# A change to a kernel

A Trainium2 kernel in raw Bass. Each change is traced through the code before it is run; then its result is given, and at the end why.

## The inputs

From the reference program:

~~~python
D_MODEL = 1024
BATCH = 1
SEQ = 512
DEPTH = 1
MLA_HEADS = 8
MLA_NOPE = 64
MLA_ROPE = 32
MLA_V = 64
MLA_Q_LORA = 512
MLA_KV_LORA = 256
DIL_HEADS = 8
DIL_HEAD_DIM = 64
DIL_PATTERNS = ((128, 1), (512, 4), (2048, 16))
DIL_WIDTH = DIL_HEADS * DIL_HEAD_DIM
MIX_WIDTH = MLA_HEADS * MLA_V + DIL_WIDTH
IN_COLS = MLA_Q_LORA + MLA_KV_LORA + MLA_ROPE + 3 * DIL_WIDTH
SPLITS = (MLA_Q_LORA,
          MLA_Q_LORA + MLA_KV_LORA,
          MLA_Q_LORA + MLA_KV_LORA + MLA_ROPE,
          MLA_Q_LORA + MLA_KV_LORA + MLA_ROPE + DIL_WIDTH,
          MLA_Q_LORA + MLA_KV_LORA + MLA_ROPE + 2 * DIL_WIDTH)
D_FF = 2816
CONV_WIDTH = 3
ROPE_THETA = 10000.0
EPS = 1e-6
Q_BLOCK = 128
NEG_INF = -1e30
DEPTH_2 = 2
MIX_WIDTH_2 = D_MODEL
DA_WIDTH = MIX_WIDTH_2 // 2
SC_WIDTH = MIX_WIDTH_2 // 4
LRU_WIDTH = MIX_WIDTH_2 - DA_WIDTH - SC_WIDTH
DA_HEAD_DIM = 64
DA_HEADS = DA_WIDTH // (2 * DA_HEAD_DIM)
NUM_BUCKETS = 32
MAX_DISTANCE = 128
SUBLN_EPS = 1e-5
SC_KERNEL = 3
def setup_inputs(seed=0):
    out = dict(first_inputs(seed))
    for name, value in second_inputs(seed + 1).items():
        if name != "x":
            out[name + "_2"] = value
    return out
def setup_inputs(seed=0):
    import zlib
    import numpy as np
    out = dict(_drawn_inputs(seed))
    spreads = {}
    factors = {'g_mix_norm': 5.883,
     'g_q_lat': 8.0,
     'g_kv_lat': 3.434,
     'g_mla_q_nope': 8.0,
     'g_mla_q_pe': 8.0,
     'g_mla_k_nope': 8.0,
     'g_mla_k_pe': 8.0,
     'g_dil_q': 8.0,
     'g_dil_k': 8.0,
     'b_conv': 4.054,
     'ffn1_norm_2': 4.244,
     'lam_k1_2': 5.199,
     'lam_k2_2': 8.0,
     'subln_gain_2': 20.081,
     'lru_conv_b_2': 113.392,
     'lru_ba_2': 200.0,
     'lru_bx_2': 200.0,
     'ffn2_norm_2': 6.284,
     'final_norm_2': 20.871,
     'lru_wa_2': 28.008,
     'lru_lambda_2': 25.312,
     'lru_conv_w_2': 8.0,
     'lru_wx_2': 8.0}
    for name, (base, spread) in spreads.items():
        noise = np.random.default_rng([zlib.crc32(name.encode()), seed]).standard_normal(out[name].shape)
        drawn = base * np.exp(spread * noise) if base else spread * noise
        out[name] = __import__('jax').numpy.asarray(drawn.astype(out[name].dtype))
    for name, factor in factors.items():
        out[name] = (out[name] * factor).astype(out[name].dtype)
    return out
~~~

## The kernel

This version passes the check below. Parts that the changes do not touch are left out, as marked.

~~~python
from contextlib import ExitStack
import math
import numpy as np
import concourse.bass as bass
from concourse import mybir
from concourse.alu_op_type import AluOpType as ALU
ACT = mybir.ActivationFunctionType
F32 = mybir.dt.float32
F32R = mybir.dt.float32r
I32 = mybir.dt.int32
P = 128
S = 512
D = 1024
DT = D // P
# ... lines 15 to 42 left out
UNIT = {name: n for n, name in enumerate(UNITS)}
# ... lines 44 to 56 left out
AT = {name: v for v, name in enumerate(STREAM)}
# ... lines 58 to 67 left out
STORED = {name: v for v, name in enumerate(stored_order())}
U_ALL = len(STORED)
def column_plan():
    at, n = {}, 0
    for name, w in (("c", 8), ("b_ada", 48), ("g_mix", 8), ("g_q_lat", 4), ("g_kv_lat", 2), ("g_q", 1),
                    ("g_k", 1), ("g_dq", 1), ("g_dk", 1), ("g_ffn", 8), ("w_conv0", 44), ("w_conv1", 44),
                    ("w_conv2", 44), ("b_conv", 44), ("final", 8), ("ffn1_0", 8), ("freq_dil", 1), ("freq_mla", 1)):
        at[name] = n
# ... lines 76 to 78 left out
    at, n = {}, 0
# ... lines 80 to 82 left out
        at[name] = n
        n += w
    return at, n
COL, NCOL = column_plan()
LCOL, NLCOL = layer_plan()
CONST = {name: n * P for n, name in enumerate(("ident", "ones", "perm64", "permq"))}
QAT = {3: (0, 0, 0), 2: (1, 0, 512), 0: (1, 384, 896), 1: (2, 0, 1024)}
KAT = {0: (0, 0, 0), 1: (1, 0, 512), 3: (1, 384, 896), 2: (2, 0, 1024)}
Q_ORDER = (3, 2, 0, 1)
MAP_AT = {(0, 3): (0, 0), (1, 3): (1, 0), (0, 1): (2, 0),
          (0, 2): (0, 0), (1, 1): (2, 0), (1, 2): (1, 0), (0, 0): (0, 384), (1, 0): (1, 384)}
MAP_STEP = (((0, 3), (1, 3), (0, 1)), ((0, 2), (1, 1), (1, 2), (0, 0), (1, 0)))
MAP_ROWS = {(0, 0): ((3, 1), slice(1, 4, 2)), (0, 1): ((3,), slice(3, 4)), (1, 0): ((2, 0), slice(0, 3, 2)), (1, 1): ((1, 2, 0), slice(0, 3))}
TWO_AT = {(0, 3): (0, 0), (1, 3): (1, 0), (0, 1): (2, 0), (1, 1): (5, 0),
          (0, 2): (0, 0), (1, 2): (1, 0), (0, 0): (0, 384), (1, 0): (1, 384)}
# ... lines 98 to 103 stand in the diff
C3 = TWO_PI - C1 - C2
MAGIC = 1.5 * 2 ** 23
LOG_EXP = "natural_log_exp_and_others"
SUB_EPS = 1e-5
class Signals:
    def __init__(self, nc, ctx):
        self.nc, self.ctx = nc, ctx
        self.sems, self.count, self.value, self.built = {}, {}, {}, False
    def inc(self, kind, *step, by=1):
        if kind not in self.sems:
            self.sems[kind] = self.ctx.enter_context(self.nc.semaphore("s_" + kind))
        self.count[kind] = self.count.get(kind, 0) + by
        if self.built:
            assert self.value[step] == (kind, self.count[kind]), (kind, step)
        else:
            assert step not in self.value, step
            self.value[step] = (kind, self.count[kind])
        return self.sems[kind], by
    def land(self, kind, *step):
        return self.inc(kind, *step, by=16)
    def at(self, *step):
        if not self.built:
            return None, 0
        kind, v = self.value[step]
        return self.sems[kind], v
# ... lines 129 to 133 left out
def build(nc, wstream, ada_in, x_in, pos_in, cols_in, layer_in, const_in, strip_in, bucket_in, rel_in, lru_in, y_out):
    scratch = nc.dram_tensor("bias_by_distance", (8, 640), F32, kind="Internal").ap()
    strips_dram = nc.dram_tensor("bias_strips", (8, P, S), F32, kind="Internal").ap()
    with ExitStack() as ctx:
        sig = Signals(nc, ctx)
        inc, land, at = sig.inc, sig.land, sig.at
# ... lines 140 to 172 left out
        sq = [place(f"sq{s}", [P, S]) for s in range(2)]
        sum_hi, sum_lo = (place(name, [P, S], F32R, at_sq + n * S * 4) for n, name in enumerate(("sum_hi", "sum_lo")))
# ... lines 175 to 177 left out
        rstd = place("rstd", [P, S])
        stat = [place(f"stat{s}", [P, 16]) for s in range(4)]
        ps = ctx.enter_context(nc.psum_tensor("ps", [P, 8, S], F32))
# ... lines 181 to 191 left out
        sin_dil, cos_dq, cos_dk = (region(name, 29 + n, [P, S]) for n, name in enumerate(("sin_dil", "cos_dq", "cos_dk")))
        strip_row = region("strip_row", 32, [P, S])
        kv_hi, kv_lo = region("kv_hi", 33, [P, 2, S], F32R), region("kv_lo", 35, [P, 2, S], F32R)
        angles = [region("angle_dil", 34, [P, S]), region("angle_mla", 35, [P, S])]
        pos_i, rel = region("pos_i", 36, [1, S], I32), region("rel", 33, [32, 8])
        sin_mla, cos_q, cos_k = (region(name, 37 + n, [P, S]) for n, name in enumerate(("sin_mla", "cos_q", "cos_k")))
        onehot, dist = region("onehot", 38, [32, 2 * 640]), region("dist", 25, [8, 640])
        E = [region(f"E{s}", 33 + 2.5 * s, [P, PACKED]) for s in range(2)]
        PT, vtok = region("PT", 38, [P, PACKED]), region("vtok", 40.5, [P, 4, P])
        E_pair = {p: E if p % 2 else [region(f"EX{p}{e}", 24 + 2.5 * e, [P, PACKED]) for e in range(2)] for p in range(4, 8)}
        PT_pair = (PT, region("PT_odd", 29, [P, PACKED]))
        seed_of = {"q": region("seed_q", 40, [P, S]), "kv": rstd, "z": region("seed_z", 21, [P, S])}
        r_of = {"q": region("r_q", 40, [P, S], F32R), "kv": place("r_kv", [P, S], F32R, at_rstd), "z": region("r_z", 21, [P, S], F32R)}
        rows, rows_4 = region("rows", 41.5, [P, 16 * 64], F32R), region("rows_4", 24, [P, 9 * 32], F32R)
        otok1, newton = region("otok1", 8, [P, S]), region("newton", 23, [P, S])
# ... lines 207 to 212 stand in the diff
            return up_hi if u == N_UP else whi[u % 2]
        def lo_of(u):
            return up_lo if u == N_UP else wlo[u % 2]
        def by_heads(w):
            return w[:].rearrange("p b n -> p (b n)").rearrange("p (k e n) -> p k e n", k=2, e=2)
        def of_heads(w):
            return w[:].rearrange("p b n -> p (b n)").rearrange("p (k h e d) -> p k h e d", k=2, h=8, e=2)
        SEL_Z, SEL_P, SEL_PE, SEL_LQ, SEL_LKV, ROW_R, ROW_ONE = 0, 34, 66, 98, 130, 162, 178
        QUARTER = {"pe": 2} | {("qp", j): j for j in range(2)} | {(kind, j): j for kind in ("qn", "kn") for j in range(4)} | {("z", j): j % 4 for j in range(8)}
        STATS_AFTER = {("qn", 0): ("pe", ("qn", 0)), ("qp", 0): (("qn", 1), ("qp", 0)), ("qn", 3): (("qn", 2), ("qn", 3)), ("qp", 1): (("qp", 1),),
                       ("kn", 1): (("kn", 0), ("kn", 1)), ("kn", 3): (("kn", 2), ("kn", 3))}
        TURN_GAIN = own[:, 4:6]
        TOKEN_RMS = own[:, 12:16]
        KV_EPS, Q_EPS, LOW_ROW = own[:, 1:2], own[:, 2:3], own[:, 6:7]
        def acc(a):
            return (sq if a >= 20 else tmp[2:4])[BY_DVE.index(a) % 2]
# ... lines 229 to 245 left out
        def C(name, w=P):
            return const[:, CONST[name]:CONST[name] + w]
        def col(name, j=0):
            return cols[:, COL[name] + j:COL[name] + j + 1]
        def lcol(l, name, j=0):
            return lc[l][:, LCOL[name] + j:LCOL[name] + j + 1]
        def bank(b, m=P, n=S, lo=0):
            return ps[lo:lo + m, b, 0:n]
# ... lines 254 to 258 left out
        SQUARES = (sq[0], sq[1], tmp[2], tmp[3])
        def ffn_scale(f, j):
            return mod[:, 40 + j:41 + j] if f == "c" else 0.5
        def ffn_gain(f, j):
            if f == "c":
                return col("ffn1_0", j)
# ... lines 265 to 298 left out
        def pe_program(pe):
# ... lines 300 to 310 left out
                        hi, lo = parts(kt)
                        ins = mm3(bank(banks[m]), u % 2, kt * 2 + m, P, hi, lo, kt == order[0], kt == order[-1], (hi_of(u), lo_of(u)))
                ins.then_inc(*inc("unit", "unit", u))
            def a_parts(kt):
                return ahi[:, kt, :], alo[:, kt, :]
            def total(b, key):
                pe.matmul(bank(b), C("ones"), rstd[:], start=True, stop=True).then_inc(*inc("total", "total", key))
            def total_halves(b, key):
                pe.wait_ge(*at("ones_r"))
                pe.wait_ge(*at("sum_lo", key))
                pe.matmul(bank(b), ones_r[:], sum_hi[:], start=True, stop=False)
                pe.matmul(bank(b), ones_r[:], sum_lo[:], start=False, stop=True).then_inc(*inc("total", "total", key))
            def total_last(key, last):
# ... lines 324 to 329 stand in the diff
                k = EARLY.index(a)
                pe.wait_ge(*at("early", a))
                if k >= 2:
                    pe.wait_ge(*at("ada_copy", EARLY[k - 2]))
                for kt in range(DT):
                    g = 32 * (kt % 4)
                    ins = pe.matmul(ps[g:g + 32, ROW_BANK[k % 2], 0:2 * P], c32[:, kt, :], early[:, a, 2 * kt:2 * kt + 2, :].rearrange("p b n -> p (b n)"),
                                    start=(kt < 4), stop=(kt >= 4))
                ins.then_inc(*inc("ada_rows", "ada_rows", a))
            def ada_columns(a):
                k = EARLY.index(a)
                pe.wait_ge(*at("ada_copy", a))
# ... lines 342 to 346 left out
            def warm(n):
                for _ in range(n):
                    pe.matmul(bank(7), C("ones"), x[:, 0, :], start=True, stop=True)
# ... lines 350 to 357 left out
            def ada_sums(a, b):
                pe.wait_ge(*at("ada_sum", a))
                for m in range(2):
                    ins = pe.transpose(ps[:, b, P * m:P * (m + 1)], acc(a)[:, P * m:P * (m + 1)], C("ident"))
# ... lines 362 to 365 left out
            pe.matmul(bank(1), C("ones")[0:1, :], tmp[1][0:1, :], start=True, stop=True).then_inc(*inc("pos", "pos"))
            ada_rows(4)
            pe.wait_ge(*at("x_added", DT - 1))
            total(3, "x")
# ... lines 370 to 394 left out
            for l in range(LAYERS):
                pe.wait_ge(*at("lam_products", l))
                ins = pe.matmul(ps[:, 1, 2 * l:2 * l + 2], C("ones")[0:64, :], lsmall[l][0:64, 0:2], start=True, stop=True)
# ... lines 398 to 404 left out
            def lat_sum(kind, j):
                pe.wait_ge(*at("lat_sq", kind, j))
                b, w = (3, SEL_LQ) if kind == "q" else (2, SEL_LKV)
                for g in range(4):
                    ins = pe.matmul(ps[32 * g:32 * g + 32, b, :], sel[:, w:w + 32], sq[j % 2][:], start=(j == 0), stop=False)
# ... lines 410 to 412 left out
            pe.wait_ge(*at("rstd", "x"))
# ... lines 414 to 421 left out
            def product(t):
# ... lines 423 to 446 left out
                for n, (wh, wl, hi, lo) in enumerate(blocks):
# ... lines 448 to 451 left out
            def statistics(*tiles):
# ... lines 453 to 456 left out
                for t in tiles:
# ... lines 458 to 460 left out
                    pe.matmul(ps[g:g + 32, b, :], sel[0:k, w:w + 32], sq[NORMED.index(t) % 2][0:k, :], start=first, stop=last).then_inc(*inc("stat", "stat", t))
# ... lines 462 to 472 left out
            def scale(t, b, *free):
                for step in free:
                    pe.wait_ge(*at(*step))
                if t == "rms":
                    pe.wait_ge(*at("r", "kv"))
                    for j in range(4):
                        ins = pe.matmul(ps[:, b, j:j + 1], r_of["kv"][:, P * j:P * (j + 1)].bitcast(F32), rows[:, 512:513].bitcast(F32), start=True, stop=True)
                elif t == "pe":
                    pe.wait_ge(*at("r", "q"))
                    ins = pe.matmul(bank(b, 96), rows_4[:, 192:288], r_of["q"][:], start=True, stop=True)
                elif t[0] == "qn":
                    ins = pe.matmul(bank(b), rows[:, P * t[1]:P * t[1] + P], r_of["q"][:], start=True, stop=True)
                elif t[0] == "qp":
                    ins = pe.matmul(bank(b), rows_4[:, P * t[1]:P * t[1] + P], r_of["q"][:], start=True, stop=True)
                elif t[0] == "kn":
                    pe.wait_ge(*at("r", "kv"))
                    ins = pe.matmul(bank(b), rows[:, P * t[1]:P * t[1] + P], r_of["kv"][:], start=True, stop=True)
                else:
                    pe.wait_ge(*at("r", "z"))
                    ins = pe.matmul(bank(b), rows[:, P * t[1]:P * t[1] + P], r_of["z"][:], start=True, stop=True)
                ins.then_inc(*inc("scale", "scale", t))
# ... lines 494 to 518 left out
            def head_values(h, *free):
# ... lines 520 to 525 left out
                for j in range(4):
                    ins = pe.transpose(ps[:, 4, P * j:P * (j + 1)], src[:, P * j:P * (j + 1)], C("ident"))
                ins.then_inc(*inc("values", "values", h))
            def head_turn(h, banks):
                maps = E[h % 2] if h < 8 else E_pair[h // 2][h % 2]
                pe.wait_ge(*(at("exp", h) if h < 8 else at("norm", h)))
                for b in banks:
# ... lines 533 to 538 left out
                    for j in range(4):
                        if KAT[j][0] == b:
                            for i in range(j, 4):
                                src, to = QAT[i][2] + P * j, KAT[j][1] + P * (i - j)
                                ins = pe.transpose(ps[:, (3, 4, 3)[b], to:to + P], maps[:, src:src + P], C("ident"))
# ... lines 544 to 568 left out
            def pair_features(p):
                pe.wait_ge(*at("otok", p))
                for i in range(4):
                    ins = pe.transpose(ps[:, 5, P * i:P * (i + 1)], otok1[:, P * i:P * (i + 1)], C("ident"))
# ... lines 573 to 587 left out
            for n, t in enumerate(PROJECTED):
# ... lines 589 to 740 left out
            def feed_forward(f, a_key, before, root):
                for i in range(HALF):
# ... lines 743 to 751 left out
                    if i == 0 and root:
# ... lines 753 to 784 left out
            def layer(l):
# ... lines 786 to 794 left out
                def quarter(n):
# ... lines 796 to 799 left out
                    if n == 0:
                        pe.wait_ge(*at("rstd", f"in2{l}"))
# ... lines 802 to 825 left out
                def values(h, *free):
# ... lines 827 to 829 left out
                    for j in range(4):
                        ins = pe.transpose(ps[:, 4, P * j:P * (j + 1)], z2[:, 8 + h, P * j:P * (j + 1)], C("ident"))
                    ins.then_inc(*inc("values", "values2", l, h))
                def turn(h, banks, *free):
                    for step in free:
                        pe.wait_ge(*at(*step))
                    for b in banks:
                        pe.wait_ge(*(at("turned2", l, h, 0) if b == 2 else at("prob2", l, h)))
                        for j in range(4):
                            if KAT[j][0] == b:
                                for i in range(j, 4):
                                    src, to = QAT[i][2] + P * j, KAT[j][1] + P * (i - j)
                                    ins = pe.transpose(ps[:, (3, 4, 3)[b], to:to + P], EE[h % 2][0][:, src:src + P], C("ident"))
# ... lines 843 to 856 left out
                def features(h):
                    pe.wait_ge(*at("otok", l, h))
                    for i in range(4):
                        ins = pe.transpose(ps[:, 5, P * i:P * (i + 1)], otok[:, P * i:P * (i + 1)], C("ident"))
# ... lines 861 to 968 left out
            total_last("end", "x_21")
        def act_program(act):
# ... lines 971 to 977 left out
            def root(b, key):
                if key != "x":
                    act.preload_act_table_set(LOG_EXP)
                act.wait_ge(*at("total", key))
                act.activation(rstd[:], bank(b), ACT.Ln, bias=EPS if key == "x" else 0.0, scale=1.0 / D).then_inc(*inc("total_read", "mean_log", key))
                act.wait_ge(*at("mean_log", key))
                act.activation(rstd[:], rstd[:], ACT.Exp, scale=-0.5).then_inc(*inc("total_read", "total_read", key))
            def halves(key):
                if key == "10":
                    act.activation(ones_r[:], C("ones"), ACT.Copy).then_inc(*inc("ones_r", "ones_r"))
                act.wait_ge(*at("added", key, DT - 1))
                act.activation(sum_hi[:], rstd[:], ACT.Copy).then_inc(*inc("sum_hi", "sum_hi", key))
            def residual(name, gain, sum_key, banks_done, j0=0):
                for m in range(2 if gain else 0):
                    j = j0 + m
                    act.wait_ge(*at(name, j))
                    if gain:
                        if j == 0 and banks_done:
                            act.wait_ge(*at(*banks_done))
# ... lines 997 to 1002 stand in the diff
            def unscaled(j):
                act.wait_ge(*at("x_wo", j))
                act.wait_ge(*at("gain", 1))
                if j == 4:
                    act.wait_ge(*at("unit", N_WO + 3))
                act.activation(ahi[:, j, :], x[:, j, :], ACT.Copy, scale=gcol[:, 8 + j:9 + j]).then_inc(*inc("a_hi", "a_hi", "conv0", j))
            def modulated(key, g, sh):
                for j in range(DT):
                    if j == 6:
                        act.wait_ge(*at("sh_mm"))
                        act.activation(FIRST_SHIFT, ps[:, 4, 0:2], ACT.Copy).then_inc(*inc("first_shift", "first_shift"))
# ... lines 1014 to 1018 left out
            act.dma_start(cols[:], cols_in).then_inc(*land("d_cols", "cols"))
            act.dma_start(pos_i[:], pos_in).then_inc(*land("d_pos", "pos_i"))
            act.dma_start(const[:, 0:2 * P], const_in[:, 0:2 * P]).then_inc(*land("d_const", "const"))
            act.dma_start(const[:, 2 * P:4 * P], const_in[:, 4 * P:6 * P]).then_inc(*land("d_perm", "perm"))
            for l in range(LAYERS):
                act.dma_start(lc[l][:], layer_in[l]).then_inc(*land("d_lc", "lc", l))
            act.dma_start(rel[:], rel_in).then_inc(*land("d_hot", "rel"))
            act.dma_start(onehot[:], bucket_in[0:32, 0:1280]).then_inc(*land("d_hot", "onehot"))
# ... lines 1027 to 1031 left out
            act.preload_act_table_set(LOG_EXP)
            def own_gain(n, i):
                name, lo, w = (("g_q", 0, 64), ("g_q", 64, 32), ("g_k", 0, 64), ("freq_mla", 64, 32))[n]
                return act.activation(gains[w * i:w * i + w, n:n + 1], col(name)[lo:lo + w], ACT.Copy)
            OWN_GAIN = ((3, 0), (3, 2), (1, 0), (1, 2), (0, 0), (2, 0))
            for j in range(2, DT):
# ... lines 1038 to 1041 left out
                act.activation(SQUARES[j % 4][:], x[:, j, :], ACT.Square).then_inc(*inc("x_sq", "x_sq", "x", j))
# ... lines 1043 to 1051 left out
            def split_half(u, e):
                act.wait_ge(*at("raw", AT[UNITS[u]]))
                w = slice(8 * e, 8 * e + 8)
# ... lines 1055 to 1060 left out
            root(3, "x")
# ... lines 1062 to 1084 left out
            act.dma_start(strip_row[:], strip_in[0]).then_inc(*land("d_strip", "strip", 0))
            for l in range(LAYERS):
                act.dma_start(bd[l][:], lru_in[l]).then_inc(*land("d_bd", "bd", l))
            for l in range(LAYERS):
# ... lines 1089 to 1092 left out
                act.activation(a[:, 8:10], a[:, 8:10], ACT.Exp, scale=-1.0).then_inc(*inc("decay_act", "decay_e", l))
            act.wait_ge(*at("lam_sum"))
            for l in range(LAYERS):
                ins = act.activation(lsmall[l][:, 2:4], ps[:, 1, 2 * l:2 * l + 2], ACT.Exp)
            ins.then_inc(*inc("decay_act", "lam_exp"))
            for l in range(LAYERS):
                a = lsmall[l]
                act.wait_ge(*at("decay_1", l))
                act.activation(a[:, 12:14], a[:, 10:12], ACT.Ln).then_inc(*inc("decay_act", "decay_ln", l))
            act.wait_ge(*at("perm"))
            for name, by, gain in (("k", "permq", "g_k"),):
                act.activation(turn_by[name][:], C(by), ACT.Copy, scale=col(gain))
            act.wait_ge(*at("own_clear"))
            act.activation(tmp[3][:, 0:64].rearrange("p (g n) -> p g n", g=4), C("ident").rearrange("p (g n) -> p g n", g=4)[:, :, 16:32], ACT.Copy, scale=-1.0,
                           accum_out=LOW_ROW).then_inc(*inc("low_row", "low_row"))
            act.wait_ge(*at("turn_clear"))
            for i in range(4):
                ins = act.activation(turn_by["q"][32 * i:32 * i + 32, 32 * i:32 * i + 32], C("permq")[64:96, 64:96], ACT.Copy, scale=col("g_q")[64:96])
            ins.then_inc(*inc("turn_by", "turn_by"))
            def latent(kind, j, b, hi, gain, u=None):
                if u is not None:
                    act.wait_ge(*at("unit", u))
                act.activation(hi[:, j, :], bank(b), ACT.Copy, scale=col(gain, j)).then_inc(*inc("lat_hi", "lat_hi", kind, j))
                if j >= 2 or kind == "kv":
                    act.wait_ge(*at("lat_sum", "q", j - 2 if kind == "q" else j + 2))
                act.activation(sq[j % 2][:], bank(b), ACT.Square).then_inc(*inc("lat_sq", "lat_sq", kind, j))
# ... lines 1119 to 1121 left out
            for n, (cos, sin) in enumerate(((cos_dq, sin_dil), (cos_q, sin_mla))):
# ... lines 1123 to 1130 left out
            def split_queries(g):
# ... lines 1132 to 1134 left out
                for n, (a, b, lo, w) in enumerate(QUERY_PARTS):
# ... lines 1136 to 1140 left out
            act.preload_act_table_set(LOG_EXP)
            def squares(t, rows, b):
# ... lines 1143 to 1147 left out
                act.activation(sq[n % 2][0:rows, :], bank(b, rows), ACT.Square).then_inc(*inc("tile", "tile", t))
# ... lines 1149 to 1165 left out
            def z_move(j, b, quarters=range(4)):
# ... lines 1167 to 1171 left out
                for r in quarters:
                    w, to = slice(32 * r, 32 * r + 32), 32 * (r ^ 1)
# ... lines 1174 to 1180 left out
            def head_seed(kind, b, bias):
# ... lines 1182 to 1184 left out
                act.activation(out[:], bank(b), ACT.Ln, bias=bias).then_inc(*inc("head_seed", "head_log", kind))
                act.wait_ge(*at("head_log", kind))
                act.activation(out[:], out[:], ACT.Exp, scale=-0.5).then_inc(*inc("head_seed", "head_seed", kind))
# ... lines 1188 to 1209 left out
            def head_exp(h):
                act.wait_ge(*at("top", h))
                st, e = stat[h % 2], E[h % 2]
                for i in Q_ORDER:
                    w = slice(QAT[i][2], QAT[i][2] + P * (i + 1))
                    ins = act.activation(e[:, w], e[:, w], ACT.Exp, bias=st[:, 4 + i:5 + i], accum_out=st[:, 8 + i:9 + i])
# ... lines 1216 to 1242 left out
            def pair_exp(p, step):
                act.wait_ge(*at("pair_top", p, step))
                for e in range(2):
                    st, maps = stat_pair(p, e), E_pair[p][e]
                    for i in MAP_ROWS[step, e][0]:
                        w = slice(QAT[i][2], QAT[i][2] + P * (i + 1))
                        ins = act.activation(maps[:, w], maps[:, w], ACT.Exp, bias=st[:, 4 + i:5 + i], accum_out=st[:, 8 + i:9 + i])
# ... lines 1250 to 1312 left out
            root(6, "wo")
# ... lines 1314 to 1316 left out
            def convolved(f, i, m, off):
# ... lines 1318 to 1330 left out
                act.activation(tmp[b][:], first_gate[m][:] if i == 0 and off == 0 else bank(b), ACT.Identity, bias=col("b_conv", j), scale=col("w_conv2", j))\
                    .then_inc(*inc("conv_1", "conv_1", f, i, off, m))
            def feed_forward(f, sum_key, gain, root_key=None):
                for i in range(HALF):
# ... lines 1335 to 1339 left out
                    if i == 0 and root_key:
                        root(6, root_key)
# ... lines 1342 to 1356 left out
                for c in range(4):
# ... lines 1358 to 1361 left out
                    residual("x_" + f, gain, sum_key, None, 2 * c)
            feed_forward("c", "10", lambda j: ffn_gain("c", j))
            def layer(l):
# ... lines 1365 to 1368 left out
                root(6, f"in2{l}")
                act.preload_act_table_set(LOG_EXP)
# ... lines 1371 to 1377 left out
                def exp(h, step):
                    act.wait_ge(*at("top2", l, h, step))
                    for m in range(2):
                        st, e = stat[2 * (h % 2) + m], EE[h % 2][m]
                        for i in TWO_ROWS[step][0]:
                            w = slice(QAT[i][2], QAT[i][2] + P * (i + 1))
                            ins = act.activation(e[:, w], e[:, w], ACT.Exp, bias=st[:, 4 + i:5 + i], accum_out=st[:, 8 + i:9 + i])
# ... lines 1385 to 1397 left out
                def sub_square(h):
# ... lines 1399 to 1401 left out
                    for i in range(4):
                        ins = act.activation(sq[0][:, P * i:P * (i + 1)], ps[:, 5, P * i:P * (i + 1)], ACT.Square, accum_out=tiny(h, SUM)[:, i:i + 1])
                    ins.then_inc(*inc("sub_sq", "sub_sq", l, h))
                def sub_seed(h):
                    act.wait_ge(*at("sub_mean", l, h))
                    act.activation(tiny(h, LOG), tiny(h, MEAN), ACT.Ln, scale=1.0 / P).then_inc(*inc("sub_seed", "sub_log", l, h))
                    act.wait_ge(*at("sub_log", l, h))
                    act.activation(tiny(h, SEED), tiny(h, LOG), ACT.Exp, scale=-0.5).then_inc(*inc("sub_seed", "sub_seed", l, h))
# ... lines 1410 to 1421 left out
                def lru_gates(f):
# ... lines 1423 to 1430 left out
                    act.preload_act_table_set(LOG_EXP)
                    act.activation(W[3][:], W[1][:], ACT.Exp, scale=nsp).then_inc(*inc("tanh", "tanh", l, f))
                def lru_sqrt(f):
# ... lines 1434 to 1436 left out
                    act.preload_act_table_set(LOG_EXP)
# ... lines 1438 to 1499 left out
                act.preload_act_table_set(LOG_EXP)
                sub_square(3)
                sub_seed(3)
                split(k + 12)
                head_out(3)
                split(k + 13)
                split(k + 14)
                for c in range(4):
                    residual(f"x_wout{l}", lambda j: lcol(l, "ffn2", j), f"2{l}", None, 2 * c)
                    if c in (1, 3):
                        split(k + 15 + c // 2)
                if l + 1 < LAYERS:
                    feed_forward(f"2{l}", f"1{l + 1}", lambda j: ffn_gain(f"2{l}", j), f"2{l}")
                else:
# ... lines 1514 to 1520 stand in the diff
                r = AT[UNITS[u]] % 2
                dve.tensor_tensor(lo_of(u)[:], raw[r][:], hi_of(u)[:].bitcast(F32), ALU.subtract).then_inc(*inc("lo_dve", "lo", u))
            def root(key):
                dve.wait_ge(*at("total_read", key))
                if key == "x":
                    dve.tensor_scalar(sq[0][:], bank(3), -0.5 / D, -0.5e-6, ALU.mult, ALU.add).then_inc(*inc("rstd", "mean", key))
                    dve.tensor_tensor(sq[1][:], rstd[:], rstd[:], ALU.mult).then_inc(*inc("rstd", "seed_2", key))
                    dve.wait_ge(*at("seed_2", key))
                    dve.tensor_tensor(sq[1][:], sq[1][:], sq[0][:], ALU.mult).then_inc(*inc("rstd", "seed_m", key))
                    dve.wait_ge(*at("seed_m", key))
                    dve.scalar_tensor_tensor(rstd[:], sq[1][:], 1.5, rstd[:], ALU.add, ALU.mult).then_inc(*inc("rstd", "rstd", key))
                    return
                if key not in ("wo", "end"):
                    dve.wait_ge(*at("added", key, DT - 1))
                dve.tensor_tensor(sq[1][:], rstd[:], rstd[:], ALU.mult).then_inc(*inc("rstd", "seed_2", key))
                dve.wait_ge(*at("seed_2", key))
                dve.scalar_tensor_tensor(sq[1][:], bank(6), -0.5 / D, sq[1][:], ALU.mult, ALU.mult).then_inc(*inc("rstd", "seed_m", key))
                dve.wait_ge(*at("seed_m", key))
                dve.scalar_tensor_tensor(rstd[:], sq[1][:], 1.5, rstd[:], ALU.add, ALU.mult).then_inc(*inc("rstd", "rstd", key))
            def halves(key):
                dve.wait_ge(*at("sum_hi", key))
                dve.tensor_tensor(sum_lo[:], rstd[:], sum_hi[:].bitcast(F32), ALU.subtract).then_inc(*inc("sum_lo", "sum_lo", key))
            def clear(key):
                dve.memset(rstd[:], D * 1e-6 / P).then_inc(*inc("clear", "clear", key))
            def add_square(key, j):
                dve.wait_ge(*at("x_sq", key, j))
                dve.wait_ge(*(at("added", key, j - 1) if j else at("clear", key)))
                dve.tensor_tensor(rstd[:], rstd[:], sq[j % 2][:], ALU.add).then_inc(*inc("added", "added", key, j))
            def residual(step, name, scale, gain, sum_key, j0):
                dve.wait_ge(*at(*step))
                if sum_key == "end" and j0 == DT - 2:
                    j = DT - 2
# ... lines 1553 to 1560 stand in the diff
                        .then_inc(*inc("x", name, j0 + m))
                if gain:
                    for m in range(2):
                        j = j0 + m
                        dve.wait_ge(*at("a_hi", sum_key, j))
                        dve.scalar_tensor_tensor(alo[:, j, :], x[:, j, :], gain(j), ahi[:, j, :].bitcast(F32), ALU.mult, ALU.subtract)\
                            .then_inc(*inc("a", "a", sum_key, j))
                for m in range(2):
                    add_square(sum_key, j0 + m)
            def modulated(key, root_key, n_gain, g, sh):
                dve.wait_ge(*at("rstd", root_key))
                dve.wait_ge(*at("gain", n_gain))
                for j in range(DT + 1):
                    if j < DT:
                        if j >= 4:
                            dve.wait_ge(*at("a", key, j - 4))
                        dve.scalar_tensor_tensor(tmp[j % 4][:], x[:, j, :], gcol[:, g + j:g + j + 1], rstd[:], ALU.mult, ALU.mult)\
# ... lines 1578 to 1622 left out
            def first_scaled(j):
                dve.wait_ge(*at("gain0", j // 2))
                dve.wait_ge(*(at("a", "first", j - 4) if j >= 4 else at("rstd", "x")))
                dve.scalar_tensor_tensor(tmp[j % 4][:], x[:, j, :], gcol[:, j:j + 1], rstd[:], ALU.mult, ALU.mult)\
# ... lines 1627 to 1631 left out
            def x_added(j):
                dve.wait_ge(*at("x_sq", "x", j))
                if j == 1:
                    dve.tensor_tensor(rstd[:], SQUARES[0][:], SQUARES[1][:], ALU.add).then_inc(*inc("x_added", "x_added", j))
                else:
                    dve.wait_ge(*at("x_added", j - 1))
                    dve.tensor_tensor(rstd[:], rstd[:], SQUARES[j % 4][:], ALU.add).then_inc(*inc("x_added", "x_added", j))
            def split_half(u, e):
                dve.wait_ge(*at(*(("hi", u) if e else ("hi_half", u))))
                w = slice(8 * e, 8 * e + 8)
# ... lines 1642 to 1644 left out
            for j in range(2):
                dve.tensor_tensor(SQUARES[j][:], x[:, j, :], x[:, j, :], ALU.mult).then_inc(*inc("x_sq_dve", "x_sq", "x", j))
            dve.wait_ge(*at("x_sq", "x", 0))
# ... lines 1648 to 1651 left out
            for n, f in enumerate((col("freq_dil"), gains[:, 3:4])):
# ... lines 1653 to 1655 left out
            root("x")
# ... lines 1657 to 1702 left out
            def latent(kind, j, b, hi, lo, gain):
                dve.wait_ge(*at("lat_sq", kind, j))
                dve.scalar_tensor_tensor(lo[:, j, :], bank(b), col(gain, j), hi[:, j, :].bitcast(F32), ALU.mult, ALU.subtract)\
                    .then_inc(*inc("lat_lo", "lat_lo", kind, j))
            def angle(n):
# ... lines 1708 to 1714 left out
                for i, c in enumerate((C1, C2, C3)):
# ... lines 1716 to 1726 left out
            for n, (cos, other, g, g_other) in enumerate(((cos_dq, cos_dk, col("g_dq"), col("g_dk")), (cos_q, cos_k, gains[:, 1:2], col("g_k")))):
# ... lines 1728 to 1731 left out
            def split_queries(g):
                u = N_QB + g
                for n, (a, b, lo, w) in enumerate(QUERY_PARTS):
# ... lines 1735 to 1792 left out
            def head(t, b):
                dve.wait_ge(*at("scale", t))
                tile, rows, _, _, _ = source(t)
                if t[0] in ("qn", "kn"):
# ... lines 1797 to 1799 left out
                    for e in range(2):
                        w = slice(64 * e, 64 * e + 64)
# ... lines 1802 to 1875 left out
            def pair_norm(p):
                for e in range(2):
# ... lines 1878 to 1881 left out
                    for i in Q_ORDER:
                        w = slice(QAT[i][2], QAT[i][2] + P * (i + 1))
# ... lines 1884 to 1997 left out
            root("wo")
            modulated("conv", "wo", 1, 8, 24)
            def convolve(f, i, off):
                for d, w in ((1, "w_conv1"), (2, "w_conv0")):
                    for m in range(2):
                        j, b = 2 * i + m + off * FT, 2 * off + m
                        dve.wait_ge(*(at("conv_1", f, i, off, m) if d == 1 else at("conv_2", f, i, off, m)))
                        dve.scalar_tensor_tensor(tmp[b][:, d:], first_gate[m][:, 0:S - d] if i == 0 and off == 0 else bank(b, n=S - d), col(w, j), tmp[b][:, d:], ALU.mult, ALU.add)\
                            .then_inc(*(inc("conv", "conv_2", f, i, off, m) if d == 1 else
                                        inc("conv", "up_out" if off else "gate_out", f, i, m)))
            def feed_forward(f, sum_key, root_key=None):
                for i in range(HALF):
# ... lines 2010 to 2012 left out
                    if f == "c":
                        if i in (2, 4, 6, 8):
                            ada_acc(19 + i // 2)
                        if i == 0:
                            dve.wait_ge(*at("unit", g))
                            for m in range(2):
                                dve.tensor_tensor(first_gate[m][:], bank(m), rstd[:], ALU.mult).then_inc(*inc("first_gate", "first_gate", m))
# ... lines 2020 to 2029 left out
                    else:
                        if i == 0:
                            if root_key:
                                root(root_key)
                        split(g + 2)
                        dve.wait_ge(*at("unit", g))
                        if i == 0:
                            dve.wait_ge(*at("rstd", root_key))
                        for m in range(2):
                            if i > 0:
                                dve.wait_ge(*at("hidden", f, 2 * i - 2 + m))
                            dve.tensor_tensor(tmp[m][:], bank(m), rstd[:], ALU.mult).then_inc(*inc("gate_out", "gate_out", f, i, m))
# ... lines 2042 to 2054 left out
                clear(sum_key)
                if f == "c":
                    dve.wait_ge(*at("mod", U_ADA - 1))
                for c in range(4):
# ... lines 2059 to 2062 left out
                    residual(("unit", u) if u < len(UNITS) - 1 else ("end_mm",), "x_" + f, lambda j: ffn_scale(f, j), None if sum_key == "end" else (lambda j: ffn_gain(f, j)), sum_key, 2 * c)
            feed_forward("c", "10")
            def layer(l):
                feed_forward(f"1{l}", f"in2{l}", f"1{l}")
                k = UNIT[f"in2{l}", IN2_ORDER[0]]
                def z_out(t):
# ... lines 2069 to 2073 left out
                    dve.tensor_tensor(z2[:, t, :], bank(2 * n + m if n < 2 else 6 + m), rstd[:], ALU.mult).then_inc(*inc("z2", "z2", l, t))
# ... lines 2075 to 2094 left out
                def prob(h):
# ... lines 2096 to 2106 left out
                    for i in Q_ORDER:
                        w = slice(QAT[i][2], QAT[i][2] + P * (i + 1))
# ... lines 2109 to 2183 left out
                root(f"in2{l}")
                dve.wait_ge(*at("rstd", f"in2{l}"))
# ... lines 2186 to 2260 left out
                x_part(1)
                head_out(3)
                for c in range(2, DT):
                    x_part(c)
                    if c == 3:
                        split(k + 13)
                split(k + 14)
                for c in range(4):
                    residual(("unit", k + 13 + c // 2) if c % 2 else ("out_rest", l, 2 * c + 1), f"x_wout{l}", lambda j: 1.0,
                             lambda j: lcol(l, "ffn2", j), f"2{l}", 2 * c)
                    if c in (1, 3):
                        split(k + 15 + c // 2)
# ... lines 2273 to 2283 stand in the diff
            pool.memset(small[:, 4:5], 1.0 / 32)
            pool.memset(small[:, 3:4], 1.0).then_inc(*inc("constants", "smalls"))
            pool.memset(turn_by["q"][:], 0.0).then_inc(*inc("constants", "turn_clear"))
            pool.memset(sel[:], 0.0).then_inc(*inc("constants", "sel_clear"))
            pool.memset(own[:], 1.0).then_inc(*inc("constants", "own_clear"))
            pool.wait_ge(*at("own_clear"))
            for low in (0, 16):
                pool.memset(sel[:, SEL_LQ + low:SEL_LQ + low + 6], 1e-6 / 512)
                pool.memset(sel[:, SEL_LKV + low:SEL_LKV + low + 2], 1e-6 / 256)
                ins = pool.memset(sel[:, SEL_LKV + low + 2:SEL_LKV + low + 4], 1.0 / 256)
            ins.then_inc(*inc("constants", "sel_lat"))
            pool.wait_ge(*at("sel_lat"))
# ... lines 2296 to 2310 left out
            by_quarter = C("ident").rearrange("p (g n) -> p g n", g=4)
            pool.tensor_tensor(own[:, 3:4], C("ident")[:, 2:3], C("ident")[:, 3:4], ALU.add).then_inc(*inc("constants", "own_a"))
            pool.tensor_tensor(own[:, 7:8], C("ident")[:, 18:19], C("ident")[:, 19:20], ALU.add).then_inc(*inc("constants", "own_b"))
# ... lines 2314 to 2317 left out
            pool.tensor_tensor(sel[:, ROW_ONE + 24:ROW_ONE + 25], C("ident")[:, 70:71], C("ident")[:, 86:87], ALU.add).then_inc(*inc("constants", "row_one"))
# ... lines 2319 to 2325 left out
            pool.dma_start(scratch, dist[:]).then_inc(*land("d_scratch", "scratch"))
            pool.wait_ge(*at("scratch"))
            pool.dma_start(strips_dram, bass.AP(tensor=scratch.tensor, offset=P - 1, ap=[[640, 8], [-1, P], [1, S]]))\
                .then_inc(*land("d_strips", "strips"))
# ... lines 2330 to 2339 left out
            for r in range(4):
                w, at_ = slice(32 * r, 32 * r + 32), COL["g_dq"]
# ... lines 2342 to 2352 left out
            for n, w in enumerate((slice(0, 2), slice(2, 8))):
                pool.dma_start(kt_[64:96, w, :], kpe[64:96, :].unsqueeze(1).broadcast_to([32, w.stop - w.start, S])).then_inc(*land(f"d_kpe{n}", "k_pe", n))
# ... lines 2355 to 2359 left out
            pool.dma_start(strip_row[:], strip_in[1]).then_inc(*land("d_dil", "strip", 1))
            def strip(l, h, m):
                pool.wait_ge(*at("strips"))
                pool.dma_start(strip2[h % 2][m][:], strips_dram[2 * h + m]).then_inc(*land(f"d_strip{h % 2}{m}", "strip2", l, h, m))
            def feed_forward(f):
                if f == "c":
                    return
                for i in range(HALF):
                    for m in range(2):
                        pool.wait_ge(*at("silu", f, i, m))
                        pool.tensor_tensor(tmp[m][:], tmp[m][:], rstd[:], ALU.mult).then_inc(*inc("silu_r", "silu_r", f, i, m))
# ... lines 2371 to 2396 left out
        def sp_program(sp):
            def load(v):
                name, slot, sem = STREAM[v], raw[v % 2], f"ld{v % 2}"
                if v >= 2:
                    gone = STREAM[v - 2]
                    sp.wait_ge(*(at("ada_part", gone[1], DT - 1) if gone[0] == "ada" else at("lo", UNIT[gone])))
                if name[0] == "wo" or name[0][:4] == "wout":
                    pair, half = name[1] % 2, name[1] // 2 if name[0] == "wo" else 1 - name[1] // 2
                    for n in range(2):
                        sp.dma_start(slot[:, 8 * n:8 * n + 8, :], wstream[STORED["w_o" + name[0][2:], 2 * pair + n]][:, 8 * half:8 * half + 8, :])\
                            .then_inc(*(land(sem, "raw", v) if n else land(sem, "raw_half", v)))
                else:
                    sp.dma_start(slot[:], wstream[STORED[name]]).then_inc(*land(sem, "raw", v))
            for n in range(2):
                sp.dma_start(x[:, 4 * n:4 * n + 4, :], x_in[:, 4 * n:4 * n + 4, :]).then_inc(*land(f"d_x{n}", "x", n))
            for a in EARLY:
                if a == 5:
                    load(0)
                sp.dma_start(early[:, a], ada_in[a]).then_inc(*land(f"d_side{a}", "early", a))
            for v in range(1, len(STREAM)):
                load(v)
                if STREAM[v] == ("ada", 11):
                    for n in range(2):
# ... lines 2420 to 2430 stand in the diff
            program(Mute())
        sig.built = True
        sig.count = {}
        for program, engine in programs:
            program(engine)
    return list(range(U_ADA - ADA_EARLY))
def blocks_of(w, order):
    out = np.zeros((len(order), P, P), w.dtype)
    for n, b in enumerate(order):
        if b is not None:
            kt, c, width = b
# ... lines 2442 to 2452 left out
def ada_units(v, first, end):
    order = wide_order(end - first, 256 * first)
# ... lines 2455 to 2498 left out
def constants():
    ident = np.eye(P)
    ones = np.ones((P, P))
    blk64 = np.kron(np.eye(2), np.ones((64, 64)) / 64)
# ... lines 2503 to 2513 left out
    const = np.concatenate([ident, ones, blk64, blkq, perm64, permq], 1).astype(np.float32)
# ... lines 2515 to 2529 left out
def kernel(**inputs):
# ... lines 2531 to 2537 left out
    cols = columns_of(COL, NCOL, {
# ... lines 2539 to 2543 left out
        "final": v["final_norm_2"], "ffn1_0": v["ffn1_norm_2"][0], "freq_dil": np.tile(freq[64], 4), "freq_mla": freq_mla})
    layers = []
    lru = np.zeros((LAYERS, P, 4, P), np.float32)
    for l in range(LAYERS):
        lam = np.zeros((4, P), np.float32)
        for n, name in enumerate(("lam_q1_2", "lam_k1_2", "lam_q2_2", "lam_k2_2")):
# ... lines 2550 to 2557 left out
        for n, name in enumerate(("lru_wa_2", "lru_wx_2")):
# ... lines 2559 to 2578 left out
    args.append(nc.dram_tensor("y_out", (P, DT, S), F32, kind="ExternalOutput").ap())
    arrays["wstream"] = stream_of(v, build(nc, *args))
    r = _run(nc, [arrays], core_ids=[0])
    y = r.results[0]["y_out"]
    return np.ascontiguousarray(y.transpose(1, 0, 2).reshape(D, S).T)[None]
~~~

## The check

Each version is built for the chip and then run in the instruction-level simulator with its race detector on. The run must end, and the outputs must be finite and agree with the reference within bounds. A version can fail by a data race, a semaphore race, a deadlock, NaN or inf, wrong values, a read of memory that it has not written, or a refusal by the build. The simulator fills memory that was never written with NaN and refuses most reads of bytes that still belong to an earlier tile.

## Change 1, to the kernel above

~~~diff
--- before.py
+++ after.py
@@ -98,6 +98,7 @@
 TWO_STEP = (((0, 3), (1, 3), (0, 1), (1, 1)), ((0, 2), (1, 2), (0, 0), (1, 0)))
 TWO_ROWS = (((3, 1), slice(1, 4, 2)), ((2, 0), slice(0, 3, 2)))
 PACKED = 1280
+OUT_PIECES = ((0, 0, 4), (0, 4, 4), (1, 0, 4), (1, 4, 2), (1, 6, 1), (1, 7, 1))
 TWO_PI = 2 * math.pi
 C1 = 6.28125
 C2 = float(np.round((TWO_PI - C1) * 2 ** 22) / 2 ** 22)
@@ -207,6 +208,7 @@
         turn_by = {"q": region("turn_q", 41, [P, P]), "k": region("turn_k", 41.25, [P, P])}
         sh32, sh_part = region("sh32", 43.5, [P, DT, 32]), region("sh_part", 42, [P, 2 * P])
         first_gate = [region(f"first_gate{m}", 42 + m, [P, S]) for m in range(2)]
+        END = (slice(0, 256), slice(256, S))
         FIRST_SHIFT = own[:, 8:10]
         up_hi, up_lo = region("up_hi", 33, [P, UB, P], F32R), region("up_lo", 37, [P, UB, P], F32R)
         def hi_of(u):
@@ -324,6 +326,11 @@
                 pe.wait_ge(*at("added", key, DT - 2))
                 pe.wait_ge(*at(last, 3))
                 pe.matmul(bank(6), C("ones"), rstd[:], start=True, stop=False)
+                if key == "end":
+                    for n, w in enumerate(END):
+                        pe.wait_ge(*at("end_sq", n))
+                        pe.matmul(ps[:, 6, w], C("ones"), sq[1][:, w], start=False, stop=True).then_inc(*inc("total", "end_total", n))
+                    return
                 pe.wait_ge(*at("x_sq", key, DT - 1))
                 pe.matmul(bank(6), C("ones"), sq[1][:], start=False, stop=True).then_inc(*inc("total", "total", key))
             def ada_rows(a):
@@ -997,6 +1004,13 @@
                         act.activation(ahi[:, j, :], x[:, j, :], ACT.Copy, scale=gain(j)).then_inc(*inc("a_hi", "a_hi", sum_key, j))
                 for m in range(2):
                     j = j0 + m
+                    if sum_key == "end" and j == DT - 1:
+                        act.preload_act_table_set(LOG_EXP)
+                        act.wait_ge(*at("added", sum_key, j - 2))
+                        for n, w in enumerate(END):
+                            act.wait_ge(*at("end_x", n))
+                            act.activation(sq[1][:, w], x[:, j, w], ACT.Square).then_inc(*inc("x_sq", "end_sq", n))
+                        return
                     act.wait_ge(*at(name, j))
                     act.wait_ge(*(at("added", sum_key, j - 2) if j >= 2 else at("clear", sum_key)))
                     act.activation(sq[m][:], x[:, j, :], ACT.Square).then_inc(*inc("x_sq", "x_sq", sum_key, j))
@@ -1514,7 +1528,11 @@
                     feed_forward(f"2{l}", "end", None, f"2{l}")
             for l in range(LAYERS):
                 layer(l)
-            root(6, "end")
+            for n, w in enumerate(END):
+                act.wait_ge(*at("end_total", n))
+                act.activation(rstd[:, w], ps[:, 6, w], ACT.Ln, scale=1.0 / D).then_inc(*inc("total_read", "end_log", n))
+                act.wait_ge(*at("end_log", n))
+                act.activation(rstd[:, w], rstd[:, w], ACT.Exp, scale=-0.5).then_inc(*inc("total_read", "end_seed", n))
         def dve_program(dve):
             def split(u):
                 dve.wait_ge(*at("hi", u))
@@ -1553,8 +1571,9 @@
                     dve.scalar_tensor_tensor(x[:, j, :], bank(2), scale(j), x[:, j, :], ALU.mult, ALU.add).then_inc(*inc("x", name, j))
                     add_square("end", j)
                     dve.wait_ge(*at("unit", len(UNITS) - 1))
-                    dve.scalar_tensor_tensor(x[:, j + 1, :], bank(3), scale(j + 1), x[:, j + 1, :], ALU.mult, ALU.add)\
-                        .then_inc(*inc("x", name, j + 1))
+                    for n, w in enumerate(END):
+                        dve.scalar_tensor_tensor(x[:, j + 1, w], ps[:, 3, w], scale(j + 1), x[:, j + 1, w], ALU.mult, ALU.add)\
+                            .then_inc(*inc("x", "end_x", n))
                     return
                 for m in range(2):
                     dve.scalar_tensor_tensor(x[:, j0 + m, :], bank(2 * (j0 // 2 % 2) + m), scale(j0 + m), x[:, j0 + m, :], ALU.mult, ALU.add)\
@@ -2273,11 +2292,17 @@
                 feed_forward(f"2{l}", f"1{l + 1}" if l + 1 < LAYERS else "end", f"2{l}")
             for l in range(LAYERS):
                 layer(l)
-            root("end")
-            dve.wait_ge(*at("rstd", "end"))
-            for j in range(DT):
-                dve.wait_ge(*at("x_sq", "end", j))
-                dve.scalar_tensor_tensor(x[:, j, :], x[:, j, :], col("final", j), rstd[:], ALU.mult, ALU.mult).then_inc(*inc("y", "y", j))
+            for n, w in enumerate(END):
+                r, t = rstd[:, w], sq[1][:, w]
+                dve.wait_ge(*at("end_seed", n))
+                dve.tensor_tensor(t, r, r, ALU.mult).then_inc(*inc("rstd", "end_seed_2", n))
+                dve.wait_ge(*at("end_seed_2", n))
+                dve.scalar_tensor_tensor(t, ps[:, 6, w], -0.5 / D, t, ALU.mult, ALU.mult).then_inc(*inc("rstd", "end_seed_m", n))
+                dve.wait_ge(*at("end_seed_m", n))
+                dve.scalar_tensor_tensor(r, t, 1.5, r, ALU.add, ALU.mult).then_inc(*inc("rstd", "end_rstd", n))
+                dve.wait_ge(*at("end_rstd", n))
+                for j in range(DT):
+                    dve.scalar_tensor_tensor(x[:, j, w], x[:, j, w], col("final", j), r, ALU.mult, ALU.mult).then_inc(*inc("y", "y", n, j))
         def pool_program(pool):
             pool.memset(small[:, 0:1], 1e-6)
             pool.memset(small[:, 2:3], math.pi / 2)
@@ -2420,11 +2445,11 @@
                         sp.wait_ge(*at("head", ("qp", n)))
                         for i in range(4):
                             sp.dma_start(qt[64:96, 4 * n + i, :], q_turned[32 * i:32 * i + 32, n, :]).then_inc(*land(f"d_qpe{4 * n + i}", "q_pe", 4 * n + i))
-            for j, n in ((0, 2), (2, 2), (4, 2), (6, 1), (7, 1)):
-                sp.wait_ge(*at("y", j + n - 1))
-                sp.dma_start(y_out[:, j:j + n, :], x[:, j:j + n, :]).then_inc(*land(f"d_side{j}", "out", j))
-            for j in (0, 2, 4, 6, 7):
-                sp.wait_ge(*at("out", j))
+            for n_out, (w, j, n) in enumerate(OUT_PIECES):
+                sp.wait_ge(*at("y", w, j + n - 1))
+                sp.dma_start(y_out[:, j:j + n, END[w]], x[:, j:j + n, END[w]]).then_inc(*land(f"d_side{n_out}", "out", w, j))
+            for w, j, n in OUT_PIECES:
+                sp.wait_ge(*at("out", w, j))
         programs = ((sp_program, nc.sync), (act_program, nc.scalar), (pe_program, nc.tensor), (dve_program, nc.vector),
                     (pool_program, nc.gpsimd))
         for program, _ in programs:
~~~

### Trace

1. The hunks in order.
- `OUT_PIECES`: six triples (half, first j, count).
- `END`: column slices 0:256 and 256:512.
- `total_last`, key "end": the closing matmul on `sq[1]` becomes two, into `ps[:, 6, w]`; waits `end_sq` n, increments `total` as `end_total` n; the old wait on `x_sq` 7 goes.
- ScalarE `residual`, j = 7: two Squares of `x[:, 7, w]` into `sq[1][:, w]`; waits `added` 5 and `end_x` n; increments `x_sq` as `end_sq` n.
- ScalarE tail: `root(6, "end")` becomes Ln from `ps[:, 6, w]` and Exp on `rstd[:, w]` per half; waits `end_total` n; increments `total_read` as `end_log`, `end_seed`.
- VectorE `residual`: the update of `x[:, 7, :]` from bank 3 is split; increments `x` as `end_x` n.
- VectorE tail: `root("end")` becomes a Newton step per half on `sq[1][:, w]`, `ps[:, 6, w]`, `rstd[:, w]`, then eight scalings per half; increments `rstd` and `y`.
- SP: six stores of half width, semaphores `d_side0` to `d_side5`.

2. Does every waited step still have an increment? Removed steps are (name, 7), (`x_sq`, end, 7), (`total`, end), (`mean_log`/`total_read`, end), (`seed_2`/`seed_m`/`rstd`, end), (`y`, j), (`out`, j). The ScalarE branch returns before `act.wait_ge(*at(name, j))` for j = 7, and `range(2 if gain else 0)` is empty since gain is None. The VectorE branch returns before `add_square` for j = 7. `total_last` waits `at(last, 3)`, which is unchanged. The new steps `end_x`, `end_sq`, `end_total`, `end_log`, `end_seed`, `y` (n, j), `out` (w, j) each have one `inc`. The `out` keys (0,0), (0,4), (1,0), (1,4), (1,6), (1,7) are distinct, so the assert in `inc` holds. No printed wait lacks its increment.

3. Is there a wait cycle? The chain: VectorE `end_x` 0, 1 (after `unit` last) → ScalarE `end_sq` 0, 1 → TensorE `end_total` 0, 1 → ScalarE `end_log`/`end_seed` 0, then 1 → VectorE Newton 0, `y` (0, 0..7), Newton 1, `y` (1, 0..7) → SP. TensorE needs `added` 6, which VectorE issues before `end_x`. Both `end_sq` precede the ScalarE tail in its program. Every wait points backwards along this chain, and no deadlock appears.

4. ScalarE Squares into `sq[1]`. The previous reader of `sq[1]` is `add_square("end", 5)`, and `act.wait_ge(*at("added", sum_key, j - 2))` with j = 7 waits for `added` 5. The read of `x[:, 7, w]` waits `end_x` n. Let the `x` count before be c: `end_x` 0 is c+1, `end_x` 1 is c+2, both from VectorE, one queue. The two bank 3 reads follow `dve.wait_ge(*at("unit", len(UNITS) - 1))`. Closed by those waits.

5. Accumulation values in bank 6. The first matmul, `pe.matmul(bank(6), C("ones"), rstd[:], start=True, stop=False)`, writes all 512 columns on 128 partitions and sets their bits. Both half matmuls have `start=False` and add onto set bits. The Trainium skill, "PSUM — Partial Sum Buffer", states that the last-matmul flag has no observable effect on hardware and the bits stay set, so on a chip `stop=True` on half 0 leaves half 1 accumulating. There the sums equal the old ones per column. Whether the builder objects to a second `stop=True` in one group, the Trainium skill does not say; nothing printed refuses it.

6. Geometry of bank 6. `ps` is `[P, 8, S]` fp32, so a bank row is 512 × 4 = 2048 bytes. Half 0 is bytes 0 to 1023 of bank 6, half 1 bytes 1024 to 2047, both on all four quadrants. The same PSUM page states that two engines on one bank and quadrant at once collide even at disjoint columns, reads against reads included, and that guarding goes by bank and quadrant, not by address.

7. Does ScalarE's Ln of half 0 meet TensorE's write of half 1? Let `total` stand at t before the tail.
- TensorE, n = 0: waits `end_sq` 0, writes `ps[:, 6, 0:256]`, `total` = t+1.
- TensorE, n = 1: waits only `end_sq` 1, writes `ps[:, 6, 256:512]`, `total` = t+2.
- ScalarE, n = 0: `act.wait_ge(*at("end_total", n))` passes at t+1, then reads `ps[:, 6, 0:256]`.
The second matmul waits for nothing that follows the Ln, since `end_sq` 1 comes before it in ScalarE's program. The Ln waits for t+1, not t+2. Both become ready together: `end_sq` 1 arrives one Square after `end_sq` 0, so the second matmul runs right behind the first, just as the Ln is released. In the old code one matmul closed the bank and `act.wait_ge(*at("total", key))` covered it whole. A TensorE write and a ScalarE read of bank 6 are unordered: a bank conflict.

8. Does VectorE's read of half 0 meet other users of bank 6? `dve.scalar_tensor_tensor(t, ps[:, 6, w], -0.5 / D, t, ...)` for n = 0 follows `end_seed` 0, which implies only `end_total` 0. After `end_seed` 0, ScalarE goes straight to `end_total` 1 and the Ln on `ps[:, 6, 256:512]`, with no wait on `end_seed_m` 0. So VectorE's read is unordered with TensorE's half 1 write and with ScalarE's half 1 read. For n = 1, `end_seed` 1 follows `end_log` 1 and `end_total` 1, so that read is alone. A second conflict stands for half 0.

9. Overwrites of `rstd` and `sq[1]`. The Ln writes `rstd[:, w]`; its last reader on TensorE is the first matmul. The Trainium skill, "TensorE: Matmul & The Clock Gate", states that matmuls start and end in program order, so `end_total` 0 covers it. VectorE writes `t = sq[1][:, w]` after `end_seed` n, which follows `end_total` n, the reader of those columns. Half 1 of `sq[1]` is untouched until `end_seed` 1. These accesses are ordered by address.

10. The removed `dve.wait_ge(*at("x_sq", "end", j))` guarded the overwrite of `x[:, j, :]` against the Squares. For j = 0..6, `add_square("end", j)` already waited `x_sq` j on VectorE. For j = 7, `end_seed` n follows `end_total` n, which follows `end_sq` n. VectorE's own earlier writes of `x` precede those Squares. The loss of that wait opens nothing.

11. Stores. Waits are `y` (0,3), (0,7), (1,3), (1,5), (1,6), (1,7); pieces cover j 0..7 for both halves once. Rows are 256 × 4 = 1024 bytes contiguous. `d_side0` to `d_side5` carry one store each; the earlier `early` loads on these names landed long before, and `land` counts on from them. The definition of `EARLY` is left out. The stores of half 0 read columns that half 1's scaling does not write.

12. Weighing. The values, the wait graph and the stores hold. The unordered TensorE write against the ScalarE read of bank 6 (step 7) lacks an edge on every schedule and comes first; the VectorE read of step 8 follows. The doubt is whether the detector tracks PSUM by bank or only by address, since the columns are disjoint, in which case the version would pass. The forecast is a data race, a PSUM bank conflict on bank 6.

Verdict before the run: it fails with a data race (chance of passing: 17 in 100).

### Result

The version failed with a data race.

~~~text
PsumBankConflict: PSUM bank conflict (core 0): Activation READ(ps) and the earlier PE WRITE(ps) both use PSUM bank 6, partitions 0-31, and nothing orders them: the earlier instruction is PE instruction #11161 and engine Activation is only synchronized with PE instructions through #11160.
Prior Instruction I-15756 :  PE Matmult wait:S[s_x_sq]>=71 out=[dt.float32@ps_set+3328:[[4096, 128], [1, 256]]] in=[dt.float32@sq1_76_set+256:[[512, 128], [1, 256]], dt.float32@const_60_set+128:[[512, 128], [1, 128]]] start_tensor_calc=False stop_tensor_calc=True tile_size=(128, 128) tile_position=(0, 0)  update:S[s_total]++1
Current Instruction I-3221 : ACT Activation wait:S[s_total]>=9 out=[dt.float32@rstd_83_set:[[512, 128], [1, 256]]] in=[dt.float32@ps_set+3072:[[4096, 128], [1, 256]], 0, 0.0009765625, 0] func=ActivationFunctionType.Ln  update:S[s_total_read]++1
~~~

## Trying a fix

Step 7 found it: PE I-15756, `end_total` 1, writes bank 6 from +3328; Activation I-3221 reads +3072 with `s_total` >= 9, covering only #11160. Step 8's half 0 read is the same slip. Each half needs its own bank; bank 2's last reader precedes `added` 6.

~~~diff
--- before.py
+++ after.py
@@ -210,4 +210,5 @@
         first_gate = [region(f"first_gate{m}", 42 + m, [P, S]) for m in range(2)]
         END = (slice(0, 256), slice(256, S))
+        END_BANK = (6, 2)
         FIRST_SHIFT = own[:, 8:10]
         up_hi, up_lo = region("up_hi", 33, [P, UB, P], F32R), region("up_lo", 37, [P, UB, P], F32R)
@@ -326,10 +327,12 @@
                 pe.wait_ge(*at("added", key, DT - 2))
                 pe.wait_ge(*at(last, 3))
-                pe.matmul(bank(6), C("ones"), rstd[:], start=True, stop=False)
                 if key == "end":
                     for n, w in enumerate(END):
+                        pe.matmul(ps[:, END_BANK[n], w], C("ones"), rstd[:, w], start=True, stop=False)
+                    for n, w in enumerate(END):
                         pe.wait_ge(*at("end_sq", n))
-                        pe.matmul(ps[:, 6, w], C("ones"), sq[1][:, w], start=False, stop=True).then_inc(*inc("total", "end_total", n))
+                        pe.matmul(ps[:, END_BANK[n], w], C("ones"), sq[1][:, w], start=False, stop=True).then_inc(*inc("total", "end_total", n))
                     return
+                pe.matmul(bank(6), C("ones"), rstd[:], start=True, stop=False)
                 pe.wait_ge(*at("x_sq", key, DT - 1))
                 pe.matmul(bank(6), C("ones"), sq[1][:], start=False, stop=True).then_inc(*inc("total", "total", key))
@@ -1531,5 +1534,5 @@
             for n, w in enumerate(END):
                 act.wait_ge(*at("end_total", n))
-                act.activation(rstd[:, w], ps[:, 6, w], ACT.Ln, scale=1.0 / D).then_inc(*inc("total_read", "end_log", n))
+                act.activation(rstd[:, w], ps[:, END_BANK[n], w], ACT.Ln, scale=1.0 / D).then_inc(*inc("total_read", "end_log", n))
                 act.wait_ge(*at("end_log", n))
                 act.activation(rstd[:, w], rstd[:, w], ACT.Exp, scale=-0.5).then_inc(*inc("total_read", "end_seed", n))
@@ -2298,5 +2301,5 @@
                 dve.tensor_tensor(t, r, r, ALU.mult).then_inc(*inc("rstd", "end_seed_2", n))
                 dve.wait_ge(*at("end_seed_2", n))
-                dve.scalar_tensor_tensor(t, ps[:, 6, w], -0.5 / D, t, ALU.mult, ALU.mult).then_inc(*inc("rstd", "end_seed_m", n))
+                dve.scalar_tensor_tensor(t, ps[:, END_BANK[n], w], -0.5 / D, t, ALU.mult, ALU.mult).then_inc(*inc("rstd", "end_seed_m", n))
                 dve.wait_ge(*at("end_seed_m", n))
                 dve.scalar_tensor_tensor(r, t, 1.5, r, ALU.add, ALU.mult).then_inc(*inc("rstd", "end_rstd", n))
~~~

Within either bank the order is TensorE write, `end_total` n, Ln, `end_seed` n, VectorE read; the other half uses another bank. Bank 2 held column tile 6, whose update precedes `added` 6, which TensorE awaits. Both openings precede `end_total` 0, so overwriting `rstd` stays ordered. Each bank has its own opening matmul. No count changes. The remaining risk is a left-out late use of bank 2 or a fault hidden further on; it looks small. Chance of passing: 88 in 100.

The patched version passed the check.

The run confirms that half 0 in bank 6 and half 1 in bank 2 leave no conflict that the check finds; the patched version was not run on a chip. The patch cures the fault and keeps the overlap of the halves, at the price of one more opening matmul. That no left-out line uses bank 2 late rested on the pass. The reader hunks were not tested alone. Staying in bank 6 would instead need more waits between the halves.

## Why change 1 failed

The rule that decides the case comes from the Trainium skill, "PSUM — Partial Sum Buffer": two engines on one bank and quadrant collide even at disjoint columns, so the order has to go by bank and quadrant, not by address. In the kernel before the change one matmul closed the whole bank, and `act.wait_ge(*at("total", key))` covered it.

By that page, overlap on a chip raises `PSUM_COLLISION` (status 1004) and readers mostly get wrong data (not run).

The trace in hindsight. Steps 7 and 12 decided it. The failing run settles the doubt of step 12: between two engines the detector tracks PSUM by bank and partitions, so disjoint columns do not help. It also bears on step 5: the build accepted two `stop=True` matmuls in one group. The conflict of step 8 was not reported; the patched version removes it too, and no run tested it alone. Step 11 rested on the left-out `EARLY`, and the patched version, with the same six stores, passed.

To carry over. When one PSUM result is split into column pieces so that a reader can start early, compute the bank of each piece. A reader of one piece must be ordered against every other engine's access to the same bank and quadrant, or each piece needs its own bank.
